# A change to a kernel

A Trainium2 kernel in Tile for eight cores. Each change is traced through the code before it is run; then its result is given, and at the end why.

## The inputs

From the reference program:

~~~python
D_MODEL = 2048
BATCH = 1
SEQ = 1024
DEPTH = 1
CHUNK = 64
HEAD_DIM = 64
N_HEADS = 16
N_KV_HEADS = 2
GROUP = N_HEADS // N_KV_HEADS
ATTN_WIDTH = N_HEADS * HEAD_DIM
KV_WIDTH = N_KV_HEADS * HEAD_DIM
WINDOW = 128
WINDOW_CHUNKS = WINDOW // CHUNK
BAND = WINDOW_CHUNKS * CHUNK
N_BUCKETS = 32
MAX_DISTANCE = 128
CONV_WIDTH = D_MODEL // 2
CONV_K = 3
D_MIX = ATTN_WIDTH + CONV_WIDTH
SPLIT_SIZES = (ATTN_WIDTH, KV_WIDTH, KV_WIDTH, ATTN_WIDTH,
               CONV_WIDTH, CONV_WIDTH, CONV_WIDTH, CONV_WIDTH)
SPLIT_POINTS = tuple(int(s) for s in np.cumsum(SPLIT_SIZES)[:-1])
IN_COLS = int(sum(SPLIT_SIZES))
EPS = 1e-6
NEG = -1e30
kernel_name = "hymba_swa_sink_shortconv_t5bias"
_drawn_inputs = setup_float32
def setup_float32(seed: int = 0) -> dict:
    key = jax.random.key(0)
    ks = jax.random.split(key, 9)
    f32 = jnp.float32
    x = jax.random.normal(ks[0], (BATCH, SEQ, D_MODEL), f32)
    norm_w = 1.0 + 0.02 * jax.random.normal(ks[1], (DEPTH, D_MODEL), f32)
    w_in = jax.random.normal(ks[2], (DEPTH, D_MODEL, IN_COLS), f32) * D_MODEL ** -0.5
    sinks = jax.random.normal(ks[3], (DEPTH, N_HEADS), f32)
    conv_w = jax.random.normal(ks[4], (DEPTH, CONV_K, CONV_WIDTH), f32) * CONV_K ** -0.5
    conv_b = 0.01 * jax.random.normal(ks[5], (DEPTH, CONV_WIDTH), f32)
    w_out = jax.random.normal(ks[6], (DEPTH, D_MIX, D_MODEL), f32) * D_MIX ** -0.5
    rel_bias = 0.5 * jax.random.normal(ks[7], (N_BUCKETS, N_HEADS), f32)
    final_norm_w = 1.0 + 0.02 * jax.random.normal(ks[8], (D_MODEL,), f32)
    return {"x": x, "norm_w": norm_w, "w_in": w_in, "sinks": sinks,
            "conv_w": conv_w, "conv_b": conv_b, "w_out": w_out,
            "rel_bias": rel_bias, "final_norm_w": final_norm_w}
def setup_float32(seed=0):
    import zlib
    import numpy as np
    out = dict(_drawn_inputs(seed))
    spreads = {}
    factors = {'norm_w': 3.449, 'sinks': 64.0, 'conv_b': 61.587, 'final_norm_w': 8.186, 'rel_bias': 5.706}
    for name, (base, spread) in spreads.items():
        noise = np.random.default_rng([zlib.crc32(name.encode()), seed]).standard_normal(out[name].shape)
        drawn = base * np.exp(spread * noise) if base else spread * noise
        out[name] = __import__('jax').numpy.asarray(drawn.astype(out[name].dtype))
    for name, factor in factors.items():
        out[name] = (out[name] * factor).astype(out[name].dtype)
    return out
def setup_inputs():
    return {k: jnp.asarray(v).astype(jnp.bfloat16) for k, v in setup_float32(0).items()}
~~~

## The kernel

This version passes the check below.

~~~python
import math
import numpy as np
import concourse.bass as bass
import concourse.tile as tile
from concourse import mybir
from concourse.masks import make_identity
from concourse.libnrt import PhysicalAddress, get_dma_mask_from_physical, logical_to_physical_core_id
from concourse.kernels.custom_comms.operand import DstId, remote_transfer
BF = mybir.dt.bfloat16
F32 = mybir.dt.float32
ALU = mybir.AluOpType
ACTF = mybir.ActivationFunctionType
AX = mybir.AxisListType
D = 2048
KT = 16
HALO = 64
TOK = 512
EPS = 1e-6
NEG8 = -8e30
def input_shard_spec():
    q = ("core_b", "hbm")
    return {
        "w_out": (None, None, q),
        "sinks": (None, q),
        "conv_w": (None, None, q),
        "conv_b": (None, q),
        "rel_bias": (None, q),
        "final_norm_w": (q,),
    }
def _onehot():
    rel = np.arange(192) - 127
    n = -rel
    half, me = 16, 8
    ret = (n < 0).astype(np.int32) * half
    n = np.abs(n)
    nf = np.maximum(n, 1).astype(np.float32)
    large = me + (np.log(nf / me) / math.log(128 / me) * (half - me)).astype(np.int32)
    large = np.minimum(large, half - 1)
    b = ret + np.where(n < me, n, large).astype(np.int32)
    e = np.zeros((32, 192), np.float32)
    e[b, np.arange(192)] = 8.0
    return e
HALF_GROUP = 4
ENGINES = 16
def _routes(parity):
    phys = [logical_to_physical_core_id(lg, parity, trn_type="TRN2") for lg in range(128)]
    table = {}
    for lg, ps in enumerate(phys):
        chip = lg - lg % 8
        rank = lg % 8
        first = chip + rank - rank % 4
        taken, group = 0, []
        for r in range(first, first + 4):
            pd = phys[r]
            free = get_dma_mask_from_physical(ps, pd) & ~taken
            eng = [e for e in range(ENGINES) if free >> e & 1][:4]
            assert len(eng) == 4
            m = sum(1 << e for e in eng)
            taken |= m
            group.append((pd, m))
        root = phys[chip]
        table[ps] = (rank, group, (root, get_dma_mask_from_physical(ps, root)))
    return table
def kernel(tc, ins, outs):
    nc = tc.nc
    x, w_in = ins["x"], ins["w_in"]
    out = outs[0]
    ET = mybir.EngineType
    routes = [_routes(0), _routes(1)]
    with (
        tc.sbuf_pool(name="sb", bufs=1) as sb,
        tc.sbuf_pool(name="wk", bufs=2) as wk,
        tc.psum_pool(name="ps", bufs=1) as ps,
        tc.tile_pool(name="dr", bufs=1, space=bass.MemoryType.DRAM) as dr,
        tc.manual_schedule(engines={ET.PE, ET.SP, ET.DVE, ET.Activation, ET.Pool}),
    ):
        warm = sb.tile([128, 512], BF, name="warm")
        nc.vector.memset(warm[:], 0.0)
        wps = ps.tile([128, 512], F32, tag="b7", name="wps")
        for _ in range(9):
            nc.tensor.matmul(wps[:], warm[:, 0:128], warm[:], start=True, stop=True)
        params = sb.tile([24, 128], BF, name="params")
        nc.scalar.dma_start(out=params[0:16, :], in_=ins["norm_w"][0].rearrange("(a b) -> a b", a=16))
        nc.scalar.dma_start(out=params[16:22, :], in_=ins["conv_w"][0].rearrange("t (a b) -> (t a) b", a=2))
        nc.scalar.dma_start(out=params[22:24, :], in_=ins["conv_b"][0].rearrange("(a b) -> a b", a=2))
        ident = sb.tile([128, 128], BF, name="ident")
        make_identity(nc, ident[:])
        pid_sp = nc.sync.partition_id()
        half_sp, cq_sp = pid_sp // 4, pid_sp % 4
        pid_g = nc.gpsimd.partition_id()
        cq_g = pid_g % 4
        pid_v = nc.vector.partition_id()
        half_v, cq_v = pid_v // 4, pid_v % 4
        xT = sb.tile([128, KT, HALO + TOK], BF, name="xT")
        Wkv = sb.tile([128, KT, 256], BF, tag="wA", name="Wkv")
        Wq = sb.tile([128, KT, 256], BF, tag="wB", name="Wq")
        Wg = sb.tile([128, KT, 2, 256], BF, tag="wC", name="Wg")
        Wc = sb.tile([128, KT, 3, 256], BF, name="Wc")
        wv = w_in[0].rearrange("(k p) c -> p k c", p=128)
        w5 = w_in[0][:, 1280:6400].rearrange("(k p) (s c) -> p k s c", p=128, s=5)
        csl = bass.ds(cq_sp * 256, 256)
        cslg = bass.ds(cq_g * 256, 256)
        ks = [(0, 1), (1, 2), (2, 4), (4, 8), (8, 12), (12, 16)]
        def load_x(k0, k1):
            nc.sync.dma_start_transpose(
                out=xT[:, k0:k1, HALO:], in_=x[0][bass.ds(half_sp * 512, 512), 128 * k0 : 128 * k1]
            )
        def load_kv(eng, k0, k1):
            eng.dma_start(out=Wkv[:, k0:k1, :], in_=wv[:, k0:k1, 1024:1280])
        load_kv(nc.scalar, 0, 4)
        relb = sb.tile([32, 4], BF, name="relb")
        nc.scalar.dma_start(out=relb[:], in_=ins["rel_bias"][:, :])
        eh = nc.inline_tensor(_onehot(), name="t5_onehot")
        eh_sb = sb.tile([32, 192], F32, name="eh_sb")
        nc.scalar.dma_start(out=eh_sb[:], in_=eh[:, :])
        sink = sb.tile([128, 2], BF, name="sink")
        def load_g(eng, k0, k1, cs):
            if k1 - k0 == 1:
                eng.dma_start(out=Wg[:, k0, :, :], in_=w5[:, k0, 0:5:4, cs])
            else:
                for s in range(2):
                    eng.dma_start(out=Wg[:, k0:k1, s, :], in_=w5[:, k0:k1, 4 * s, cs])
        for k0, k1 in ks[:3]:
            load_g(nc.gpsimd, k0, k1, cslg)
        identf = sb.tile([128, 128], F32, name="identf")
        make_identity(nc, identf[:])
        for h in range(2):
            src = ins["sinks"][0].rearrange("(p h) -> h p", h=2)[h : h + 1, :]
            nc.gpsimd.dma_start(out=sink[64 * h : 64 * h + 64, :], in_=src.to_broadcast([64, 2]))
        ones = sb.tile([128, 2], F32, name="ones")
        nc.vector.memset(ones[:], 1.0)
        mhalf = sb.tile([128, 8], F32, name="mhalf")
        nc.vector.memset(mhalf[:], -0.5)
        epsb = sb.tile([128, 1], F32, name="epsb")
        nc.vector.memset(epsb[:], EPS)
        flags = sb.tile([128, 4], F32, name="flags")
        nc.vector.memset(flags[:, 0:1], 0.0)
        nc.vector.memset(flags[:, 1:2], 1.0)
        nc.vector.memset(flags[:, 2:3], NEG8)
        nc.vector.memset(flags[:, 3:4], 0.0)
        keep = sb.tile([128, 1], F32, name="keep")
        nc.vector.tensor_copy(keep[:], flags[:, bass.ds(half_v, 1)])
        negm = sb.tile([128, 1], F32, name="negm")
        nc.vector.tensor_copy(negm[:], flags[:, bass.ds(half_v + 2, 1)])
        pT_ps = ps.tile([128, 24], BF, tag="b7", name="pT_ps")
        nc.tensor.transpose(pT_ps[:], params[:], ident[0:24, 0:24])
        pT = sb.tile([128, 24], F32, name="pT")
        nc.vector.tensor_copy(pT[:], pT_ps[:])
        def load_group(k0, k1):
            load_x(k0, k1)
            nc.sync.dma_start(out=Wq[:, k0:k1, :], in_=wv[:, k0:k1, csl])
            if k0 >= 4:
                load_kv(nc.sync, k0, k1)
                load_g(nc.sync, k0, k1, csl)
        for k0, k1 in ks[:4]:
            load_group(k0, k1)
        relf = sb.tile([32, 4], F32, name="relf")
        t_sb = sb.tile([4, 192], BF, name="t_sb")
        xs0 = sb.tile([128, 2, HALO + TOK], BF, name="xs0")
        xs = [xs0[:, k] if k < 2 else xT[:, k] for k in range(KT)]
        acc = sb.tile([128, HALO + TOK], F32, name="acc")
        wkv = sb.tile([128, KT, 2, 64], BF, name="wkv")
        P1 = [ps.tile([128, TOK], F32, tag=f"b{i}", name=f"p1_{i}") for i in range(7)]
        def lhs1(i, k):
            if i == 0:
                return wkv[:, k, :, :].rearrange("p a b -> p (a b)")
            j = (i - 1) % 2
            if i < 3:
                return Wq[:, k, 128 * j : 128 * j + 128]
            return Wg[:, k, (i - 3) // 2, 128 * j : 128 * j + 128]
        def mm1(i, k):
            nc.tensor.matmul(P1[i][:], lhs1(i, k), xs[k][:, HALO:], start=(k == 0), stop=(k == KT - 1))
        sqs = {}
        def square(k):
            sq = wk.tile([128, TOK], F32, tag="w0", name="sq")
            nc.scalar.activation(sq[:], xT[:, k, HALO:], ACTF.Square)
            sqs[k] = sq
        def scale(k):
            nc.vector.tensor_scalar(xs[k][:, HALO:], xT[:, k, HALO:], pT[:, k : k + 1], None, op0=ALU.mult)
        def accum(k):
            if k == 0:
                nc.vector.tensor_copy(acc[:, HALO:], sqs[k][:])
            else:
                nc.vector.tensor_add(acc[:, HALO:], acc[:, HALO:], sqs[k][:])
        def halo():
            sqh = sb.tile([128, KT, HALO], F32, name="sqh")
            nc.scalar.activation(sqh[:], xT[:, :, 0:HALO], ACTF.Square)
            nc.vector.tensor_tensor(
                xs0[:, :, 0:HALO], xT[:, 0:2, 0:HALO], pT[:, 0:2].unsqueeze(2).to_broadcast([128, 2, HALO]), op=ALU.mult
            )
            nc.vector.tensor_tensor(
                xT[:, 2:, 0:HALO], xT[:, 2:, 0:HALO], pT[:, 2:KT].unsqueeze(2).to_broadcast([128, KT - 2, HALO]), op=ALU.mult
            )
            nc.vector.tensor_reduce(acc[:, 0:HALO], sqh[:].rearrange("p k t -> p t k"), axis=AX.X, op=ALU.add)
        scr = dr.tile([4, 64, 192], BF, name="scr")
        bias = sb.tile([128, 2, 2, 128], BF, name="bias")
        for k0, k1 in [(0, 4)] + ks[3:]:
            if k0 == 4:
                load_group(8, 12)
                nc.sync.dma_start_transpose(out=xT[:, :, 0:HALO], in_=x[0][bass.ds(half_sp * 448, 64), :])
                nc.sync.dma_start(out=scr[:], in_=t_sb[:].unsqueeze(1).to_broadcast([4, 64, 192]))
                load_group(12, 16)
                sf = scr[:].rearrange("h i u -> h (i u)")
                for p in range(2):
                    for h in range(2):
                        src = sf[2 * p + h : 2 * p + h + 1, 63 : 63 + 64 * 191].rearrange("o (i u) -> (o i) u", u=191)[:, 0:128]
                        nc.sync.dma_start(out=bias[64 * h : 64 * h + 64, 0, p, :], in_=src)
            if k0 == 12:
                halo()
            nc.vector.tensor_copy(
                wkv[:, k0:k1, :, :],
                Wkv[:, k0:k1, :].rearrange("p k (s h c) -> p k s h c", s=2, h=2)[:, :, :, bass.ds(cq_v // 2, 1), :].rearrange("p k s o c -> p k s (o c)"),
            )
            for k in range(k0, k1):
                square(k)
                scale(k)
                if k >= 1:
                    accum(k - 1)
                if k < 12:
                    for i in (1, 2, 0, 3, 4, 5, 6):
                        mm1(i, k)
                if k == 3:
                    nc.vector.tensor_copy(relf[:], relb[:])
                    t_ps = ps.tile([4, 192], F32, tag="b7", name="t_ps")
                    nc.tensor.matmul(t_ps[:], relf[:], eh_sb[:], start=True, stop=True)
                    nc.vector.tensor_copy(t_sb[:], t_ps[:])
        accum(KT - 1)
        def load_c(s, k0, k1):
            nc.sync.dma_start(out=Wc[:, k0:k1, s, :], in_=w5[:, k0:k1, 1 + s, csl])
        for s in range(3):
            for k0, k1 in ((0, 8), (8, 16)):
                load_c(s, k0, k1)
        wo = sb.tile([128, KT, 512], BF, name="wo")
        nc.sync.dma_start(out=wo[:], in_=ins["w_out"][0].rearrange("(k p) c -> p k c", p=128))
        xres = sb.tile([128, 4, 512], BF, name="xres")
        nc.sync.dma_start(
            out=xres[:],
            in_=x[0][bass.ds(half_sp * 512, 512), bass.ds(cq_sp * 512, 512)].rearrange("(t p) c -> p t c", p=128),
        )
        fw = sb.tile([128, 512], BF, name="fw")
        nc.sync.dma_start(out=fw[:], in_=ins["final_norm_w"].rearrange("(a b) -> a b", a=1).to_broadcast([128, 512]))
        st = ps.tile([128, 8], F32, tag="b7", name="st")
        blk = [HALO, HALO + 128, HALO + 256, HALO + 384, 0]
        for j, b in enumerate(blk):
            nc.tensor.matmul(st[:, j : j + 1], acc[:, b : b + 128], ones[:, 0:1], start=True, stop=True, skip_group_check=True)
        r = sb.tile([128, 5], F32, name="r")
        nc.vector.tensor_scalar(r[:], st[:, 0:5], 1.0 / D, EPS, op0=ALU.mult, op1=ALU.add)
        nc.gpsimd.tensor_tensor(r[:], r[:], mhalf[:, 0:5], op=ALU.pow)
        bias0 = sb.tile([128, 2, 2, 128], BF, name="bias0")
        nc.vector.tensor_copy(bias[:, 1, :, :], bias[:, 0, :, :])
        nc.vector.tensor_copy(bias0[:], bias[:])
        nc.vector.tensor_scalar(bias0[:, 0, :, 0:64], bias[:, 0, :, 0:64], negm[:], None, op0=ALU.add)
        sinkf = sb.tile([128, 2], F32, name="sinkf")
        nc.vector.tensor_copy(sinkf[:], sink[:])
        for i in (0, 1):
            for k in range(12, KT):
                mm1(i, k)
        RB = sb.tile([128, HALO + TOK], F32, name="RB")
        RBp = ps.tile([128, TOK], F32, tag="b7", name="RBp")
        for j in range(4):
            nc.tensor.matmul(RBp[:, 128 * j : 128 * j + 128], r[:, j : j + 1].to_broadcast([128, 128]), identf[:], start=True, stop=True, skip_group_check=True)
        nc.scalar.copy(RB[:, HALO:], RBp[:])
        for k in range(12, KT):
            mm1(2, k)
        hb = ps.tile([128, 2, HALO], F32, tag="b7", name="hb")
        nc.tensor.matmul(hb[:, 0, :], r[:, 4:5].to_broadcast([128, 128]), identf[:, 0:HALO], start=True, stop=True, skip_group_check=True)
        for k in range(KT):
            nc.tensor.matmul(hb[:, 1, :], lhs1(0, k), xs[k][:, 0:HALO], start=(k == 0), stop=(k == KT - 1), skip_group_check=True)
        nc.scalar.copy(RB[:, 0:HALO], hb[:, 0, :])
        for i in (3, 4, 5, 6):
            for k in range(12, KT):
                mm1(i, k)
        kvT = sb.tile([128, HALO + TOK], BF, name="kvT")
        kT2 = sb.tile([128, HALO + TOK], BF, name="kT2")
        nc.vector.tensor_mul(kvT[:, HALO:], P1[0][:], RB[:, HALO:])
        qT = []
        for p in range(2):
            t = sb.tile([128, TOK], BF, name=f"qT{p}")
            nc.vector.tensor_mul(t[:], P1[1 + p][:], RB[:, HALO:])
            qT.append(t)
        nc.vector.tensor_mul(kvT[:, 0:HALO], hb[:, 1, :], RB[:, 0:HALO])
        nc.scalar.copy(kT2[64:128, :], kvT[0:64, :])
        sg = [sb.tile([128, TOK], BF, name=f"sg{i}") for i in range(4)]
        def silu(i):
            gs = wk.tile([128, TOK], F32, tag=f"gs{i % 2}", name="gs")
            nc.vector.tensor_mul(gs[:], P1[3 + i][:], RB[:, HALO:])
            nc.scalar.activation(sg[i][:], gs[:], ACTF.Silu)
        RB2 = sb.tile([128, HALO + TOK], F32, name="RB2")
        nc.gpsimd.tensor_mul(RB2[:], RB[:], RB[:])
        gv = Wg[:].rearrange("p (t r a) s c -> p t r (a s c)", t=2, r=8)
        yv = [
            Wkv[:].rearrange("p (r a) c -> p r (a c)", r=8),
            Wq[:].rearrange("p (r a) c -> p r (a c)", r=8),
            gv[:, 0],
            gv[:, 1],
        ]
        yss = sb.tile([128, 4, 8, 2], BF, name="yss")
        nc.gpsimd.memset(yss[:], 0.0)
        ysend = sb.tile([128, 4, 512], BF, name="ysend")
        ssend = sb.tile([128, 4, 2], BF, name="ssend")
        v_sb = sb.tile([128, 8, 64], BF, name="v_sb")
        PT = sb.tile([128, 16, 128], BF, name="PT")
        sst = {}
        def scores(s, bank):
            S = ps.tile([128, 2, 2, 128], F32, tag=bank, name="S")
            bt = bias0 if s == 0 else bias
            nc.tensor.matmul(S[:], ident[:], bt[:], start=True, stop=False, skip_group_check=True)
            for c in range(2):
                n = 2 * s + c
                for p in range(2):
                    for h in range(2):
                        r_ = slice(64 * h, 64 * h + 64)
                        kt = kvT if h == 0 else kT2
                        nc.tensor.matmul(
                            S[r_, c, p, :], qT[p][r_, 64 * n : 64 * n + 64], kt[r_, 64 * n : 64 * n + 128],
                            start=False, stop=True, skip_group_check=True,
                        )
            sst[s] = S
        def smax(s):
            S = sst[s]
            mx = wk.tile([128, 2, 2], F32, name="mx")
            nc.vector.tensor_reduce(mx[:], S[:], axis=AX.X, op=ALU.max)
            mm = wk.tile([128, 2, 2], F32, name="mm")
            nc.vector.scalar_tensor_tensor(
                mm[:], mx[:], 0.125, sinkf[:].unsqueeze(1).to_broadcast([128, 2, 2]), op0=ALU.mult, op1=ALU.max
            )
            nm = wk.tile([128, 2, 2], F32, name="nm")
            nc.vector.tensor_scalar(nm[:], mm[:], -1.0, None, op0=ALU.mult)
            sd = wk.tile([128, 2, 2], F32, name="sd")
            nc.vector.tensor_tensor(sd[:], sinkf[:].unsqueeze(1).to_broadcast([128, 2, 2]), mm[:], op=ALU.subtract)
            es = sb.tile([128, 2, 2], F32, name=f"es{s}")
            den = sb.tile([128, 2, 2], F32, name=f"den{s}")
            E = wk.tile([128, 2, 2, 128], F32, tag="w0" if s < 2 else "w2", name="E")
            for c in range(2):
                for p in range(2):
                    nc.scalar.activation(
                        E[:, c, p, :], S[:, c, p, :], ACTF.Exp, scale=0.125,
                        bias=nm[:, c, p : p + 1], accum_out=den[:, c, p : p + 1],
                    )
            nc.scalar.activation(es[:], sd[:], ACTF.Exp)
            sst[s] = (E, den, es)
        def snorm(s):
            E, den, es = sst[s]
            nc.vector.tensor_add(den[:], den[:], es[:])
            nc.vector.reciprocal(den[:], den[:])
            Pn = wk.tile([128, 2, 2, 128], BF, name="Pn")
            nc.gpsimd.tensor_tensor(Pn[:], E[:], den[:].unsqueeze(3).to_broadcast([128, 2, 2, 128]), op=ALU.mult)
            sst[s] = Pn
        def transp(s, bank):
            pt_ps = ps.tile([128, 4, 128], BF, tag=bank, name="pt_ps")
            for i in range(4):
                nc.tensor.transpose(pt_ps[:, i, :], sst[s][:, i // 2, i % 2, :], ident[:])
            nc.scalar.copy(PT[:, 4 * s : 4 * s + 4, :], pt_ps[:])
        m_at = [sb.tile([128, 2, 256], BF, name=f"m_at{t}") for t in range(2)]
        m_cA = sb.tile([128, 2, 256], BF, name="m_cA")
        m_cB = [sb.tile([128, 256], BF, name=f"m_cB{j}") for j in range(2)]
        r_at = [sb.tile([128, 4, 2, 256], BF, name=f"r_at{t}") for t in range(2)]
        r_cA = sb.tile([128, 4, 2, 256], BF, name="r_cA")
        r_cB = [sb.tile([128, 4, 256], BF, name=f"r_cB{j}") for j in range(2)]
        def values(t, bank):
            O = ps.tile([128, 2, 256], F32, tag=bank, name=f"O{t}")
            for n in range(4 * t, 4 * t + 4):
                for p in range(2):
                    for h in range(2):
                        nc.tensor.matmul(
                            O[64 * h : 64 * h + 64, p, 64 * n - 256 * t : 64 * n - 256 * t + 64], v_sb[:, n, :], PT[:, 2 * n + p, 64 * h : 64 * h + 64],
                            start=True, stop=True, skip_group_check=True,
                        )
            for p in range(2):
                nc.vector.tensor_mul(m_at[t][:, p, :], O[:, p, :], sg[p][:, 256 * t : 256 * t + 256])
        u = [sb.tile([128, 2 + TOK], F32, name=f"u{j}") for j in range(2)]
        class Conv:
            def __init__(self, part, j, dst):
                self.part, self.j, self.dst = part, j, dst
                self.t0 = HALO + 256 * part
                self.lo = self.t0 - 2 if part == 0 else self.t0
                self.nt = 258 if part == 0 else 256
            def mm(self, i):
                a, n = (self.t0, 256) if i == 2 else (self.lo, self.nt)
                t = ps.tile([128, 258], F32, tag=f"b{3 + i}", name="cps")
                for k in range(KT):
                    nc.tensor.matmul(t[:, 0:n], Wc[:, k, i, 128 * self.j : 128 * self.j + 128], xs[k][:, a : a + n], start=(k == 0), stop=(k == KT - 1))
                return t
            def h(self):
                hp = self.mm(0)
                self.hs = wk.tile([128, 258], F32, name="hs")
                nc.vector.tensor_mul(self.hs[:, 0 : self.nt], hp[:, 0 : self.nt], RB2[:, self.lo : self.lo + self.nt])
            def zpre(self):
                self.z = sb.tile([128, 256], F32, name=f"z{self.part}{self.j}")
                b0 = 256 * self.part
                nc.gpsimd.tensor_mul(self.z[:], RB[:, self.t0 : self.t0 + 256], sg[2 + self.j][:, b0 : b0 + 256])
            def c(self):
                j, b0 = self.j, 256 * self.part
                cp = self.mm(1)
                o = self.lo - HALO + 2
                nc.vector.tensor_mul(u[j][:, o : o + self.nt], self.hs[:, 0 : self.nt], cp[:, 0 : self.nt])
                if self.part == 0:
                    nc.vector.tensor_scalar(u[j][:, 0:2], u[j][:, 0:2], keep[:], None, op0=ALU.mult)
                cw = lambda t: pT[:, 16 + 2 * t + j : 17 + 2 * t + j]
                y = wk.tile([128, 256], F32, name="y")
                nc.scalar.activation(y[:], u[j][:, b0 : b0 + 256], ACTF.Identity, scale=cw(0), bias=pT[:, 22 + j : 23 + j])
                nc.vector.scalar_tensor_tensor(y[:], u[j][:, b0 + 1 : b0 + 257], cw(1), y[:], op0=ALU.mult, op1=ALU.add)
                nc.vector.scalar_tensor_tensor(y[:], u[j][:, b0 + 2 : b0 + 258], cw(2), y[:], op0=ALU.mult, op1=ALU.add)
                nc.vector.tensor_mul(self.z[:], y[:], self.z[:])
            def b(self):
                bp = self.mm(2)
                nc.vector.tensor_mul(self.dst, bp[:, 0:256], self.z[:])
        def lhs2(kk, T):
            t0 = 128 * T
            if kk < 8:
                return r_at[T // 2][:, kk // 2, kk % 2, t0 % 256 : t0 % 256 + 128]
            a, j = (kk - 8) % 4, (kk - 8) // 4
            if T < 2:
                return r_cA[:, a, j, t0 : t0 + 128]
            return r_cB[j][:, a, t0 - 256 : t0 - 128]
        def wrow(kk):
            if kk < 8:
                return kk
            return 8 + 2 * ((kk - 8) % 4) + (kk - 8) // 4
        def proj(T, c0, c1, bank):
            n = c1 - c0
            op = ps.tile([128, 512], F32, tag=bank, name=f"op{T}")
            for kk in range(KT):
                nc.tensor.matmul(op[:, 0:n], lhs2(kk, T), wo[:, wrow(kk), c0:c1], start=(kk == 0), stop=(kk == KT - 1))
            yf = wk.tile([128, 512], F32, tag="gs0", name="yf")
            nc.vector.tensor_add(yf[:, 0:n], op[:, 0:n], xres[:, T, c0:c1])
            junk = wk.tile([128, 512], F32, tag="w2", name="junk")
            ss = wk.tile([128, 1], F32, name="ss")
            nc.scalar.activation(junk[:, 0:n], yf[:, 0:n], ACTF.Square, accum_out=ss[:])
            nc.vector.tensor_mul(ysend[:, T, c0:c1], yf[:, 0:n], fw[:, c0:c1])
            return ss
        def sums(T, ss):
            nc.vector.tensor_copy(ssend[:, T, 0:1], ss[:])
            nc.vector.tensor_tensor(ssend[:, T, 1:2], ss[:], ssend[:, T, 0:1], op=ALU.subtract)
        def final(T):
            tot = wk.tile([128, 2], F32, name="tot")
            nc.vector.tensor_reduce(tot[:], yss[:, T].rearrange("p (h a) o -> p h a o", h=2), axis=AX.XY, op=ALU.add)
            rs = wk.tile([128, 2], F32, name="rs")
            nc.scalar.activation(rs[:], tot[:], ACTF.Sqrt, scale=1.0 / D, bias=epsb[:])
            nc.vector.reciprocal(rs[:], rs[:])
            for h in range(2):
                o = yv[T][:, 4 * h : 4 * h + 4]
                nc.vector.tensor_scalar(o, o, rs[:, h : h + 1], None, op0=ALU.mult)
                nc.sync.dma_start(out=out[0][512 * h + 128 * T : 512 * h + 128 * T + 128, :].rearrange("p (a c) -> p a c", a=4), in_=o)
        with tc.collective(
            replica_groups=[list(range(8))],
            shared_outs=[r_at[0][:], r_at[1][:], r_cA[:], r_cB[0][:], r_cB[1][:], Wkv[:], Wq[:], Wg[:], yss[:]],
            sems=10,
        ) as cc:
            def group_send(pieces):
                for arm in tc.SwitchCoreId([ET.Pool], n=256):
                    rank, group, _ = routes[arm.node_id_4 & 1][arm.pa.phys]
                    for s, src, dst in pieces:
                        transfers = []
                        for pd, m in group:
                            pa = PhysicalAddress.from_phys(pd)
                            transfers.append(remote_transfer(
                                dst_ids=[DstId(rid=pa.rid, pnc=pa.pnc)], dma_engine_mask=m,
                                remote_sem=cc.sems[s].sem, src=src, dst=dst[:, rank % 4],
                            ))
                        cc.remote_dma_fused(transfers)
                for s, src, dst in pieces:
                    cc.wait_inc(cc.sems[s], ENGINES, acquire=[dst])
            def root_send(pieces):
                for arm in tc.SwitchCoreId([ET.Pool], n=256):
                    table = routes[arm.node_id_4 & 1]
                    rank, _, (pd, m) = table[arm.pa.phys]
                    pa = PhysicalAddress.from_phys(pd)
                    for s, src, dst in pieces:
                        eng = [1 << e for e in range(ENGINES) if m >> e & 1]
                        n = len(eng) // len(src)
                        cc.remote_dma_fused([
                            remote_transfer(
                                dst_ids=[DstId(rid=pa.rid, pnc=pa.pnc)], dma_engine_mask=sum(eng[n * i : n * i + n]),
                                remote_sem=cc.sems[s].sem, src=a, dst=b[:, rank],
                            )
                            for i, (a, b) in enumerate(zip(src, dst))
                        ])
                        if rank == 0:
                            got = sum(bin(v[2][1]).count("1") for v in table.values() if v[2][0] == pd)
                            cc.wait_inc(cc.sems[s], got, acquire=dst)
            A0, A1 = Conv(0, 0, m_cA[:, 0, :]), Conv(0, 1, m_cA[:, 1, :])
            B0, B1 = Conv(1, 0, m_cB[0][:]), Conv(1, 1, m_cB[1][:])
            silu(0)
            scores(0, "b7")
            smax(0)
            silu(1)
            scores(1, "b0")
            silu(2)
            smax(1)
            scores(2, "b1")
            silu(3)
            for cv in (A0, A1, B0, B1):
                cv.zpre()
            smax(2)
            scores(3, "b2")
            snorm(0)
            A0.h()
            snorm(1)
            smax(3)
            A0.c()
            snorm(2)
            A0.b()
            vt_ps = ps.tile([128, 8, 128], BF, tag="b6", name="vt_ps")
            for n in range(8):
                nc.tensor.transpose(vt_ps[:, n, :], kvT[:, 64 * n : 64 * n + 128], ident[:])
            nc.scalar.copy(v_sb[:], vt_ps[:, :, 64:128])
            transp(0, "b7")
            transp(1, "b0")
            snorm(3)
            A1.h()
            values(0, "b6")
            A1.c()
            A1.b()
            transp(2, "b1")
            transp(3, "b2")
            B0.h()
            values(1, "b7")
            B0.c()
            B0.b()
            group_send([(0, m_at[0][:], r_at[0][:]), (1, m_cA[:], r_cA[:]), (9, m_at[1][:], r_at[1][:]), (2, m_cB[0][:], r_cB[0][:])])
            sums(0, proj(0, 0, 512, "b0"))
            root_send([(4, [ysend[:, 0], ssend[:, 0]], [yv[0], yss[:, 0]])])
            B1.h()
            B1.c()
            B1.b()
            group_send([(3, m_cB[1][:], r_cB[1][:])])
            final(0)
            sums(1, proj(1, 0, 512, "b1"))
            root_send([(5, [ysend[:, 1], ssend[:, 1]], [yv[1], yss[:, 1]])])
            sums(2, proj(2, 0, 512, "b2"))
            root_send([(6, [ysend[:, 2], ssend[:, 2]], [yv[2], yss[:, 2]])])
            final(1)
            sa = proj(3, 0, 256, "b6")
            sb_ = proj(3, 256, 512, "b7")
            nc.vector.tensor_add(sb_[:], sa[:], sb_[:])
            sums(3, sb_)
            root_send([(7, [ysend[:, 3, 0:256]], [yv[3][:, :, 0:256]]), (8, [ysend[:, 3, 256:512], ssend[:, 3]], [yv[3][:, :, 256:512], yss[:, 3]])])
            final(2)
            final(3)
~~~

## The check

Each version is built for the chip and then run in the instruction-level simulator with its race detector on. The run must end, and the outputs must be finite and agree with the reference within bounds. A version can fail by a data race, a semaphore race, a deadlock, NaN or inf, wrong values, a read of memory that it has not written, or a refusal by the build. The simulator fills memory that was never written with NaN and refuses most reads of bytes that still belong to an earlier tile. Tile gives a tile its slot at its first write; tiles of one tag take their slots in the order in which the code first writes them, while other ready work may be reordered; a deadlock over slots is found when the kernel is built.

## Change 1, to the kernel above

~~~diff
--- before.py
+++ after.py
@@ -77,8 +77,10 @@
         warm = sb.tile([128, 512], BF, name="warm")
         nc.vector.memset(warm[:], 0.0)
         wps = ps.tile([128, 512], F32, tag="b7", name="wps")
-        for _ in range(9):
+        for _ in range(6):
             nc.tensor.matmul(wps[:], warm[:, 0:128], warm[:], start=True, stop=True)
+        tabs = sb.tile([128, 2], F32, name="tabs")
+        nc.vector.memset(tabs[:], 1.0)
         params = sb.tile([24, 128], BF, name="params")
         nc.scalar.dma_start(out=params[0:16, :], in_=ins["norm_w"][0].rearrange("(a b) -> a b", a=16))
         nc.scalar.dma_start(out=params[16:22, :], in_=ins["conv_w"][0].rearrange("t (a b) -> (t a) b", a=2))
@@ -107,7 +109,9 @@
             )
         def load_kv(eng, k0, k1):
             eng.dma_start(out=Wkv[:, k0:k1, :], in_=wv[:, k0:k1, 1024:1280])
-        load_kv(nc.scalar, 0, 4)
+        load_kv(nc.scalar, 0, 2)
+        nc.scalar.activation(tabs[:, 1:2], tabs[:, 0:1], ACTF.Silu)
+        load_kv(nc.scalar, 2, 4)
         relb = sb.tile([32, 4], BF, name="relb")
         nc.scalar.dma_start(out=relb[:], in_=ins["rel_bias"][:, :])
         eh = nc.inline_tensor(_onehot(), name="t5_onehot")
@@ -146,6 +150,9 @@
         nc.tensor.transpose(pT_ps[:], params[:], ident[0:24, 0:24])
         pT = sb.tile([128, 24], F32, name="pT")
         nc.vector.tensor_copy(pT[:], pT_ps[:])
+        wps2 = ps.tile([128, 512], F32, tag="b6", name="wps2")
+        for _ in range(2):
+            nc.tensor.matmul(wps2[:], warm[:, 0:128], warm[:], start=True, stop=True)
         def load_group(k0, k1):
             load_x(k0, k1)
             nc.sync.dma_start(out=Wq[:, k0:k1, :], in_=wv[:, k0:k1, csl])
@@ -172,7 +179,7 @@
             nc.tensor.matmul(P1[i][:], lhs1(i, k), xs[k][:, HALO:], start=(k == 0), stop=(k == KT - 1))
         sqs = {}
         def square(k):
-            sq = wk.tile([128, TOK], F32, tag="w0", name="sq")
+            sq = wk.tile([128, TOK], F32, tag=f"w{k % 2}", name="sq")
             nc.scalar.activation(sq[:], xT[:, k, HALO:], ACTF.Square)
             sqs[k] = sq
         def scale(k):
@@ -194,7 +201,12 @@
             nc.vector.tensor_reduce(acc[:, 0:HALO], sqh[:].rearrange("p k t -> p t k"), axis=AX.X, op=ALU.add)
         scr = dr.tile([4, 64, 192], BF, name="scr")
         bias = sb.tile([128, 2, 2, 128], BF, name="bias")
-        for k0, k1 in [(0, 4)] + ks[3:]:
+        def pick_kv(k0, k1):
+            nc.vector.tensor_copy(
+                wkv[:, k0:k1, :, :],
+                Wkv[:, k0:k1, :].rearrange("p k (s h c) -> p k s h c", s=2, h=2)[:, :, :, bass.ds(cq_v // 2, 1), :].rearrange("p k s o c -> p k s (o c)"),
+            )
+        for k0, k1 in [(0, 2)] + ks[2:]:
             if k0 == 4:
                 load_group(8, 12)
                 nc.sync.dma_start_transpose(out=xT[:, :, 0:HALO], in_=x[0][bass.ds(half_sp * 448, 64), :])
@@ -207,23 +219,24 @@
                         nc.sync.dma_start(out=bias[64 * h : 64 * h + 64, 0, p, :], in_=src)
             if k0 == 12:
                 halo()
-            nc.vector.tensor_copy(
-                wkv[:, k0:k1, :, :],
-                Wkv[:, k0:k1, :].rearrange("p k (s h c) -> p k s h c", s=2, h=2)[:, :, :, bass.ds(cq_v // 2, 1), :].rearrange("p k s o c -> p k s (o c)"),
-            )
             for k in range(k0, k1):
                 square(k)
                 scale(k)
-                if k >= 1:
-                    accum(k - 1)
+                if k == k0 and k > 0:
+                    pick_kv(k0, k1)
+                if k == 1:
+                    pick_kv(0, 2)
+                if k >= 2:
+                    accum(k - 2)
                 if k < 12:
-                    for i in (1, 2, 0, 3, 4, 5, 6):
+                    for i in (1, 2, 3, 4, 5, 6, 0):
                         mm1(i, k)
                 if k == 3:
                     nc.vector.tensor_copy(relf[:], relb[:])
                     t_ps = ps.tile([4, 192], F32, tag="b7", name="t_ps")
                     nc.tensor.matmul(t_ps[:], relf[:], eh_sb[:], start=True, stop=True)
                     nc.vector.tensor_copy(t_sb[:], t_ps[:])
+        accum(KT - 2)
         accum(KT - 1)
         def load_c(s, k0, k1):
             nc.sync.dma_start(out=Wc[:, k0:k1, s, :], in_=w5[:, k0:k1, 1 + s, csl])
@@ -330,7 +343,7 @@
             nc.vector.tensor_tensor(sd[:], sinkf[:].unsqueeze(1).to_broadcast([128, 2, 2]), mm[:], op=ALU.subtract)
             es = sb.tile([128, 2, 2], F32, name=f"es{s}")
             den = sb.tile([128, 2, 2], F32, name=f"den{s}")
-            E = wk.tile([128, 2, 2, 128], F32, tag="w0" if s < 2 else "w2", name="E")
+            E = wk.tile([128, 2, 2, 128], F32, tag=f"w{s % 2}", name="E")
             for c in range(2):
                 for p in range(2):
                     nc.scalar.activation(
@@ -481,25 +494,25 @@
                             cc.wait_inc(cc.sems[s], got, acquire=dst)
             A0, A1 = Conv(0, 0, m_cA[:, 0, :]), Conv(0, 1, m_cA[:, 1, :])
             B0, B1 = Conv(1, 0, m_cB[0][:]), Conv(1, 1, m_cB[1][:])
-            silu(0)
+            for i in range(4):
+                silu(i)
+            for cv in (A0, A1, B0, B1):
+                cv.zpre()
             scores(0, "b7")
             smax(0)
-            silu(1)
             scores(1, "b0")
-            silu(2)
             smax(1)
             scores(2, "b1")
-            silu(3)
-            for cv in (A0, A1, B0, B1):
-                cv.zpre()
-            smax(2)
             scores(3, "b2")
             snorm(0)
+            smax(2)
             A0.h()
             snorm(1)
             smax(3)
+            nc.scalar.activation(tabs[:, 1:2], tabs[:, 0:1], ACTF.Sqrt)
+            snorm(2)
             A0.c()
-            snorm(2)
+            snorm(3)
             A0.b()
             vt_ps = ps.tile([128, 8, 128], BF, tag="b6", name="vt_ps")
             for n in range(8):
@@ -507,7 +520,6 @@
             nc.scalar.copy(v_sb[:], vt_ps[:, :, 64:128])
             transp(0, "b7")
             transp(1, "b0")
-            snorm(3)
             A1.h()
             values(0, "b6")
             A1.c()
~~~

### Trace

1. Diff hunks, in order.
- Warm-up: 9 matmuls into `wps` (b7) become 6. New `tabs` [128, 2] F32, memset to 1.0 on DVE.
- `load_kv(nc.scalar, 0, 4)` becomes (0, 2) and (2, 4), with a Silu on `tabs` between them.
- New `wps2` on tag b6, two matmuls.
- `sq` moves from tag w0 to `w{k % 2}`.
- The kv copy becomes `pick_kv`; the group list becomes `[(0, 2)] + ks[2:]`.
- The loop body changes: pick placement, `accum(k - 2)`, `mm1` order with 0 last, an extra `accum(KT - 2)`.
- `E` goes from w0/w2 to `w{s % 2}`.
- The silu and zpre calls move ahead of the scores, `smax(2)` moves, a Sqrt on `tabs` is added, and `snorm(2)` and `snorm(3)` move earlier.

2. Warm-up and `tabs`. `nc.vector.memset(tabs[:], 1.0)` writes both columns before either activation reads `tabs[:, 0:1]`. The activations write column 1, which nothing reads. Both are SBUF to SBUF on ACT, and the functions are already used in the kernel. 8 bytes of data per partition are added. Closed.

3. `wps2` takes b6 with its first write, ahead of `P1[6]`, which has the same tag and one slot. Its only accessors are two PE matmuls with `start=True, stop=True` on [128, 512] F32, exactly one bank. `P1[6]` is first written by `mm1(6, 0)`, later on PE. That matmul has `start=(k == 0)`, so it clears the bits left by the warm-up. Nothing else holds b6 at that time. Closed.

4. KV load. (0, 2) and (2, 4) together write `Wkv[:, 0:4]`; rows 4 to 15 still come from `load_group`. `pick_kv(0, 2)` and `pick_kv(2, 4)` read only rows that these DMAs write. Tile orders a traced write before a traced read. Closed for `Wkv`.

5. `sq` slots. Two tags with two slots each give four buffers. At k=0 and k=1 slots are fresh, and no accum runs. At k=2 `square(2)` takes the second w0 slot, then `accum(0)` copies. At k=4 `square(4)` needs the slot of sq 0, whose reader `accum(0)` stands at trip 2. At k=7 the w1 slot of sq 3 was freed by `accum(3)` in trip 5. At k=15 `accum(13)` runs, then `accum(14)` and `accum(15)` after the loop. Every k is added once, before the `st` matmuls read `acc`. Closed.

6. Group list. `ks[2:]` is (2, 4), (4, 8), (8, 12), (12, 16), so the trips are (0, 2), (2, 4), (4, 8), (8, 12), (12, 16). The hooks `k0 == 4` and `k0 == 12` are still met once each. Does `wkv` get all 16 rows? `pick_kv(k0, k1)` at k=2, 4, 8, 12 and `pick_kv(0, 2)` at k=1 cover 0 to 15. Coverage is complete.

7. Is each row of `wkv` written before it is read? The body, by hand:
- k=0 (k0=0): `square(0)`, `scale(0)`. `if k == k0 and k > 0` is false because k is 0. `if k == 1` is false. `if k >= 2` is false. `if k < 12` is true, so `mm1` runs for i in (1, 2, 3, 4, 5, 6, 0).
- The last of these is `mm1(0, 0)`. It calls `nc.tensor.matmul(P1[0][:], lhs1(0, 0), ...)` at once, and `lhs1` with i == 0 returns `wkv[:, 0, :, :]`.
- k=1: `pick_kv(0, 2)` now writes rows 0 and 1, and `mm1(0, 1)` reads row 1 correctly.
- k=2: `pick_kv(2, 4)` precedes `mm1(0, 2)`.

So row 0 is read one trip before the only line that writes it.

8. Could another line write `wkv` first? `wkv = sb.tile([128, KT, 2, 64], BF, name="wkv")` is a separate tile without a shared tag, and nothing memsets it. The old code had the `tensor_copy` ahead of the k loop, which put rows 0 to 3 in place before `mm1(0, 0)`; that block was removed. Moving i=0 to the end of the trip only places the read after six other matmuls of the same trip.

9. Could the schedule repair this? PE and DVE are both in `manual_schedule`, and dependencies follow the traced order. With the read traced first, the later `pick_kv(0, 2)` is a write after that read, so it is held behind the matmul rather than ahead of it. At `mm1(0, 0)` the tile has had no first write and therefore no written bytes. The stationary operand is memory never written, which the simulator fills with NaN; a check on the read meets it before any output does.

10. Remaining places. `E`: s=0, 2 on w0 and s=1, 3 on w1, four distinct buffers, after all `sq` readers; `junk` alone keeps w2. Added space is one w1 tag, 2 × 2048 bytes plus `tabs`; the listed tiles come to about 190 KiB with it, under 208 KiB. Closed.

11. `Pn` has two slots. `snorm(2)` on Pool waits for `transp(0)` on PE, and `snorm(3)` for `transp(1)`. The PE work before these (A0.h, A0.c, A0.b, `vt_ps`) needs `zpre` results, which Pool issued earlier, and nothing from `snorm(2)` or `snorm(3)`. The DVE parts of `snorm` need only `den` and `es` from ACT. No cycle forms. The four `gs` tiles fill two slots of each tag, and `silu` precedes `zpre`, which reads `sg[2]` and `sg[3]`. Closed.

12. Weighing. One fault stands, certain on every schedule: `mm1(0, 0)` reads `wkv[:, 0]` before `pick_kv(0, 2)` at k=1. NaN in `P1[0]` would be its consequence, and a refusal at build is another possible face, but the fault itself is a read of unwritten memory. The forecast is that the version fails by that read.

Verdict before the run: it reads memory that it has not written, or goes out of bounds (chance of passing: 3 in 100).

### Result

The version read memory that it had not written, or went out of bounds.

~~~text
concourse.bass_interp.WorkerFailure: Worker process crashed during simulation: 1 (exit code 1), 2 (exit code 1), 3 (exit code 1), 4 (exit code 1), 5 (exit code 1), 6 (exit code 1), 7 (exit code 1), 8 (exit code 1)
Worker 1 raised RuntimeError: Attempt to read data for sbuf tensor wkv_194 (id: 30) accessed memory that's uninitialized
(The other workers' errors are in this exception's `raised`, and on stderr.)
~~~

## Trying a fix

Step 7 found this fault. The uninitialized tensor `wkv_194` is the tile `wkv`, whose row 0 `mm1(0, 0)` reads ahead of `pick_kv(0, 2)`. The repair traces the first pick at k=0, so `if k == k0:` replaces both conditions.

~~~diff
--- before.py
+++ after.py
@@ -223,8 +223,6 @@
                 square(k)
                 scale(k)
-                if k == k0 and k > 0:
+                if k == k0:
                     pick_kv(k0, k1)
-                if k == 1:
-                    pick_kv(0, 2)
                 if k >= 2:
                     accum(k - 2)
~~~

Each trip now picks its own rows before its first `mm1(0, k)`: (0, 2), (2, 4), (4, 8), (8, 12) and (12, 16) cover all 16 rows. The pick at k=0 needs only the DMA `load_kv(nc.scalar, 0, 2)`, issued earlier, so no new wait cycle or tile arises. The remaining risk is a later fault that the early stop hid, in the moved `smax` and `snorm` calls or in the `Pn` slots. Their order shows none. Chance of passing: 93 in 100.

The patched version passed the check.

The run confirms the cause and the patch: `wkv` rows 0 and 1 are now in place before `mm1(0, 0)`, in the simulator only, since the patched version was not run on a chip. It cures the fault. It gives up the late pick for k=0: on DVE, `scale(1)` now follows `pick_kv(0, 2)` and its wait for the first KV load. The moved `smax` and `snorm` calls passed with the rest, not tested alone.

## Why change 1 failed

The rule, from the check's text: bytes must be written before an instruction reads them. In the kernel before the change, the `tensor_copy` into `wkv[:, k0:k1]` stood ahead of the k loop and filled rows 0 to 3 first.

A chip would be harmed (not run). The code never puts the k=0 weights in place for that matmul, so whatever `wkv[:, 0]` held would enter `P1[0]` and go on to `kvT`.

The trace in hindsight. The forecast was right. Step 7 decided it; steps 8 and 9 excluded another writer and a rescue by scheduling.

Step 11 is false where it says the PE work "needs `zpre` results". The matmuls of A0.h, A0.c and A0.b read `Wc` and `xs` and reuse b3, b4 and b5; the `vt_ps` transposes read `kvT` into b6. Those banks are freed by the DVE multiplies in `silu`. `z` is read only on DVE, in `c` and `b`. The finding that no cycle forms survives this, and the patched version passed with those calls in place.

The result settles step 12's doubt whether a build refusal would come instead: the simulator ran and stopped at the read. The trace named no second fault, and the run of the patched version showed none.

To carry over. When a copy that stood before a loop is moved inside it under conditions on the index, run the first trip by hand and check that each row is written before that same trip's first read, not only that all rows are covered by the end.
